# A change to a kernel

A Trainium2 kernel in raw Bass. Each change is traced through the code before it is run; then its result is given, and at the end why.

## The inputs

From the reference program:

~~~python
D_MODEL = 1024
BATCH = 1
SEQ = 256
DEPTH = 1
CHUNK = 64
EPS = 1e-6
GLA_HEADS = 4
GLA_DK = 64
GLA_DV = 128
GLA_GATE_RANK = 16
GLA_GATE_TAU = 16.0
GLA_GATE_BIAS_INIT = 2.0
ATT_HEADS = 8
ATT_DH = 64
N_BACK_CHUNKS = 8
BAND_CHUNKS = N_BACK_CHUNKS + 1
REL_CLIP = 256
MASK_VALUE = -1e30
N_EXPERTS = 32
TOP_K = 4
D_FF = D_MODEL
SWIGLU_ALPHA = 1.702
SWIGLU_LIMIT = 7.0
MOE_BLOCK = 256
GLA_QK_W = GLA_HEADS * GLA_DK
GLA_V_W = GLA_HEADS * GLA_DV
ATT_W = ATT_HEADS * ATT_DH
MIX_W = GLA_V_W + ATT_W
IN_SIZES = (GLA_QK_W, GLA_QK_W, GLA_V_W, GLA_GATE_RANK, GLA_V_W, ATT_W, ATT_W, ATT_W)
IN_W = sum(IN_SIZES)
IN_SPLITS = [int(s) for s in np.cumsum(IN_SIZES)[:-1]]
kernel_name = "hybrid_gla_bandattn_moe_block"
_drawn_inputs = setup_inputs
def setup_inputs(seed: int = 0) -> dict:
    key = jax.random.key(seed)
    ks = jax.random.split(key, 17)
    f32 = jnp.float32
    L, D = DEPTH, D_MODEL
    nrm = lambda k, shape, s: jax.random.normal(k, shape, f32) * s
    return {
        "x": nrm(ks[0], (BATCH, SEQ, D), 1.0),
        "norm1_g": 1.0 + nrm(ks[1], (L, D), 0.02),
        "w_in": nrm(ks[2], (L, D, IN_W), D ** -0.5),
        "gla_gate_up": nrm(ks[3], (L, GLA_GATE_RANK, GLA_QK_W), GLA_GATE_RANK ** -0.5),
        "gla_gate_bias": GLA_GATE_BIAS_INIT + nrm(ks[4], (L, GLA_QK_W), 0.1),
        "gla_norm_g": 1.0 + nrm(ks[5], (L, GLA_DV), 0.02),
        "q_norm_g": 1.0 + nrm(ks[6], (L, ATT_DH), 0.02),
        "k_norm_g": 1.0 + nrm(ks[7], (L, ATT_DH), 0.02),
        "rel_bias": nrm(ks[8], (L, ATT_HEADS, 2 * REL_CLIP + 1), 0.3),
        "w_out": nrm(ks[9], (L, MIX_W, D), MIX_W ** -0.5),
        "norm2_g": 1.0 + nrm(ks[10], (L, D), 0.02),
        "router_w": nrm(ks[11], (L, D, N_EXPERTS), D ** -0.5),
        "router_b": nrm(ks[12], (L, N_EXPERTS), 0.01),
        "moe_w_in": nrm(ks[13], (L, N_EXPERTS, D, 2 * D_FF), D ** -0.5),
        "moe_b_in": nrm(ks[14], (L, N_EXPERTS, 2 * D_FF), 0.01),
        "moe_w_out": nrm(ks[15], (L, N_EXPERTS, D_FF, D), D_FF ** -0.5),
        "moe_b_out": nrm(ks[16], (L, N_EXPERTS, D), 0.01),
    }
def setup_inputs(seed=0):
    import zlib
    import numpy as np
    out = dict(_drawn_inputs(seed))
    spreads = {}
    factors = {'q_norm_g': 3.012,
     'k_norm_g': 8.0,
     'moe_b_in': 8.0,
     'moe_b_out': 8.0,
     'gla_norm_g': 2.912,
     'router_b': 2.815}
    for name, (base, spread) in spreads.items():
        noise = np.random.default_rng([zlib.crc32(name.encode()), seed]).standard_normal(out[name].shape)
        drawn = base * np.exp(spread * noise) if base else spread * noise
        out[name] = __import__('jax').numpy.asarray(drawn.astype(out[name].dtype))
    for name, factor in factors.items():
        out[name] = (out[name] * factor).astype(out[name].dtype)
    return out
~~~

## The kernel

This version passes the check below. Parts that the changes do not touch are left out, as marked.

~~~python
import math
from contextlib import ExitStack
import concourse.bass as bass
from concourse import mybir
P = 128
D = 1024
S = 256
T = S // P
CHUNK = 64
NCH = S // CHUNK
KD = D // P
EPS = 1e-6
GH, GDK, GDV, GRANK, GTAU = 4, 64, 128, 16, 16.0
# ... lines 14 to 16 left out
NE, TOPK, F = 32, 4, 1024
ALPHA, LIMIT = 1.702, 7.0
SIG_LIMIT = 1.0 / (1.0 + math.exp(-ALPHA * LIMIT))
GROUP = 512
UNITS = 4
# ... lines 22 to 24 left out
PLACE = {g: i for i, g in enumerate(ORDER)}
GROUP_COL = (1552, 2064, 2576, 0, 512, 1040)
LR_COL = 1024
SLOTS = 64
ROUNDS = S // SLOTS
PAIRS = 2
EPI = 2 * PAIRS
ITERS = NE // EPI
SPARE_F = 2048
ROWS_IN, ROWS_OUT = 2, 4
# ... lines 35 to 59 left out
def build(nc, x, norm1_g, w_in, gla_gate_up, gla_gate_bias, gla_norm_g, q_norm_g, k_norm_g,
          rel_bias, w_out, norm2_g, router_w, router_b, moe_w_in, moe_b_in, moe_w_out,
          moe_b_out, out):
    with ExitStack() as ctx:
        def sb(name, shape, dt=F32):
            return ctx.enter_context(nc.sbuf_tensor(name, shape, dt))
        def sem(name):
            return ctx.enter_context(nc.semaphore(name))
        with nc.sbuf_tensor("below_area", [P, RING * CHUNK_F + T * D], F32):
            with nc.sbuf_tensor("mix_parts", [P, 15104], F32R) as mix_parts:
                mixes = mix_parts[:, :]
# ... lines 71 to 77 left out
        area = sb("area", [P, 15104])
        bias_parts = sb("bias_parts", [P, 3 * D], BF16)
        ident = sb("ident", [P, P])
        later = sb("later", [P, P])
        earlier = sb("earlier", [P, P], BF16)
# ... lines 83 to 88 left out
        slot_iota = slot_count[:, 1:]
# ... lines 90 to 95 left out
        stat = sb("stat", [P, 128])
        gates = sb("gates", [P, T, NE])
# ... lines 98 to 105 left out
        def part(base, off, *dims):
            n = 1
            for d in dims:
                n *= d
            v = base[:, off:off + n]
            if len(dims) == 1:
                return v
            names = "abc"[:len(dims)]
            return v.rearrange("p (%s) -> p %s" % (" ".join(names), " ".join(names)),
                               **{c: d for c, d in zip(names, dims)})
# ... lines 116 to 120 left out
        hT = part(area, 0, KD, S)
        mixT = hT
        proj = part(area, 2048, T, 6 * GROUP)
        proj_parts = mixes[:, 2048:2048 + T * 6 * GROUP]
        o = 8192
        gla_qT = part(area, o, 2, S)
        log_a = part(area, o + 512, T, S)
        decay_tok = part(area, o + 1024, T, S)
        k_dec = part(area, o + 1536, T, S)
        state = part(area, o + 2048, NCH, 2, S)
        x_squares = part(area, 2048, T, D)
        gla_o = part(area, o + 4096, T, GROUP)
        out_gate = part(area, o + 5120, T, GROUP)
        lrT = part(area, o + 6144, S)
        w_lr = part(area, o + 6400, KD, 32)
        gate_up = part(area, o + 4096, S)
        gate_bias = part(area, o + 4352, S)
        z = part(area, o + 4608, T, S)
        params = part(area, o + 6784, P)
        row_gains = area[32:36, o + 6656:o + 6912]
# ... lines 141 to 150 left out
        bias_staged = [part(area, o + 5632, D // 2).bitcast(BF16), part(spare, 5 * SPARE_F + D, D // 2).bitcast(BF16),
                       part(area, o + 5120, D // 2).bitcast(BF16)]
# ... lines 153 to 157 left out
        mix_high[6], mix_low[6] = part(mixes, 1024, 2, GROUP), part(mixes, o + 1024, 2, GROUP)
        mixT_high = part(mixes, 0, KD, S)
        mixT_low = part(mixes, o, KD, S)
        places = [ring[:, s, :] for s in range(RING)] + [part(area, 10240, CHUNK_F), part(area, 6144, CHUNK_F), over_acc]
        half_place = part(area, 0, CHUNK_F // 2)
        sig = part(area, 6144, 2, GROUP)
        actT = part(area, 6144, KD, P)
        lin_c = part(area, 7168, 2, GROUP)
        y_high, y_low = part(mixes, 7168, 2, GROUP), part(mixes, 8192, 2, GROUP)
        act_t = part(area, 8192, 2, GROUP)
        x1 = [part(area, at, T, GROUP) for at in (2048, 5120)]
        x1T = [part(area, at, KD, P) for at in (7168, 9216)]
# ... lines 170 to 178 stand in the diff
        route_tmp = part(area, 14976, T, NE)
        bank = [ctx.enter_context(nc.psum_tensor(f"bank{i}", [P, 512], F32)) for i in range(8)]
        g1_in, g1_turned, g1_ready = map(sem, ("g1_in", "g1_turned", "g1_ready"))
        x_in0, params_in, small_in, router_in, rel_in, bias_in = map(
            sem, ("x_in0", "params_in", "small_in", "router_in", "rel_in", "bias_in"))
# ... lines 184 to 193 left out
        pool_step, ident_ready, consts_ready, pads_ready = map(sem, ("pool_step", "ident_ready", "consts_ready", "pads_ready"))
        bias_step, bias_placed = map(sem, ("bias_step", "bias_placed"))
        vec_step = sem("vec_step")
        sq1, root1, rstd1 = map(sem, ("sq1", "root1", "rstd1"))
        router_scaled = sem("router_scaled")
        params_turned, gains_ready = map(sem, ("params_turned", "gains_ready"))
        hT_psum, hT_written, hT_high_ready, hT_low_ready = map(
            sem, ("hT_psum", "hT_written", "hT_high_ready", "hT_low_ready"))
        w_high_ready, w_low_ready, units_used = map(sem, ("w_high_ready", "w_low_ready", "units_used"))
        proj_ready = sem("proj_ready")
        lr_psum, lr_ready, z_psum, z_ready, abs_z, log_ready = map(sem, ("lr_psum", "lr_ready", "z_psum", "z_ready", "abs_z", "log_ready"))
        qk_squared, qk_summed, qk_root, qk_normed = map(sem, ("qk_squared", "qk_summed", "qk_root", "qk_normed"))
        qkT_psum, qkT_ready = map(sem, ("qkT_psum", "qkT_ready"))
        score_psum, score_ready, max_ready, exp_ready, prob_ready = map(
            sem, ("score_psum", "score_ready", "max_ready", "exp_ready", "prob_ready"))
        glaq_psum, glaq_ready = map(sem, ("glaq_psum", "glaq_ready"))
        rev_psum, rev_exp, kdec_ready = map(sem, ("rev_psum", "rev_exp", "kdec_ready"))
        probT_psum, probT_ready, probT_dve = map(sem, ("probT_psum", "probT_ready", "probT_dve"))
        u_psum, state_ready = map(sem, ("u_psum", "state_ready"))
        att_psum, att_ready = map(sem, ("att_psum", "att_ready"))
        gate_sig, gla_psum, gla_squared, gla_summed, gla_root, gla_normed = map(
            sem, ("gate_sig", "gla_psum", "gla_squared", "gla_summed", "gla_root", "gla_normed"))
        glaT_psum, glaT_ready = map(sem, ("glaT_psum", "glaT_ready"))
        mix_psum, x1_ready, rows_used, first_pick_ready = map(sem, ("mix_psum", "x1_ready", "rows_used", "first_pick_ready"))
        sq2, root2, rstd2 = map(sem, ("sq2", "root2", "rstd2"))
        mix_high_ready, mix_low_ready, mix_units_used = map(sem, ("mix_high_ready", "mix_low_ready", "mix_units_used"))
        att_low_ready, gla_low_ready, gate_applied = map(sem, ("att_low_ready", "gla_low_ready", "gate_applied"))
        sq2_bias, logitT_psum, logitT_ready = map(sem, ("sq2_bias", "logitT_psum", "logitT_ready"))
        x1T_psum, x1T_act, x1T_dve, logit_psum, top_ready, top_expd = map(
            sem, ("x1T_psum", "x1T_act", "x1T_dve", "logit_psum", "top_ready", "top_expd"))
        mask_ready, rank_psum, count_psum, slots_ready, flags_ready = map(
            sem, ("mask_ready", "rank_psum", "count_psum", "slots_ready", "flags_ready"))
        gated_ready, bias_pick_ready = map(sem, ("gated_ready", "bias_pick_ready"))
        chunks_used, route_ready, pack_psum, pack_ready, hidden_psum = map(
            sem, ("chunks_used", "route_ready", "pack_psum", "pack_ready", "hidden_psum"))
        lin_clipped, sig_ready, gate_ready, hidden_ready = map(
            sem, ("lin_clipped", "sig_ready", "gate_ready", "hidden_ready"))
# ... lines 231 to 237 stand in the diff
        def mix_weights(u):
            pair, dh = MIX_UNITS[u]
            return w_out_half[pair // 2][:, 2 * (pair % 2):2 * (pair % 2) + 2, dh * GROUP:(dh + 1) * GROUP]
        HT_ORDER = ((0, 0), (1, 0), (0, 1), (1, 1))
        HT_SPLIT_ORDER = ((0, 0), (0, 1), (1, 0), (1, 1))
# ... lines 243 to 250 left out
        def flag_column(quad, rnd):
            return (rnd - 1) * ITERS + quad
        def all_rounds(eng, run, last=None, more=None):
            for it in range(PLACED_ITERS):
                run(it, it, 0)
            with eng.Fori(PLACED_ITERS, ITERS - 1) as it:
                run(it, it, 0)
            run(ITERS - 1, ITERS - 1, 0)
            eng.wait_ge(flags_ready, 1)
            with eng.If(eng.value_load(flags[0:1, 24:25], min_val=0, max_val=1) != 0):
# ... lines 261 to 263 left out
                eng.reg_mov(done, ITERS)
                for rnd in range(1, ROUNDS):
                    with eng.Fori(0, ITERS) as quad:
                        col = eng.snap(quad + (rnd - 1) * ITERS)
                        flag = eng.value_load(flags[0:1, bass.ds(col, 1)], min_val=0, max_val=1)
                        with eng.If(flag != 0):
                            it = eng.snap(done, min_val=ITERS, max_val=ITERS * ROUNDS)
                            run(it, quad, rnd)
# ... lines 272 to 284 left out
        def _(sp):
# ... lines 286 to 291 left out
            def fill(buf, full, quad, c, piece=None, pieces=1):
                job, r = divmod(c, JOB_CHUNKS)
                if r < IN_CHUNKS:
                    k, e = divmod(r, 2)
                    rows = slice(k * ROWS_IN * P, (k + 1) * ROWS_IN * P)
                    src = moe_w_in[0, bass.ds(quad * EPI + 2 * job + e, 1), rows, :]
# ... lines 298 to 340 left out
            sp.dma_start(gate_bias, bass.AP(gla_gate_bias.tensor, gla_gate_bias.offset, [[0, P], [1, S]])).then_inc(small_in, 16)
# ... lines 342 to 454 left out
            def store_sums(more_follows):
                for n in range(0 if more_follows else 4):
                    sp.wait_ge(comb_added, 4 * PAIRS * ITERS - 3 + n)
# ... lines 458 to 506 left out
        def _(act):
            act.dma_start(params[0:8, :], norm1_g[0].rearrange("(k p) -> k p", p=P)).then_inc(g1_in, 16)
            units = [0]
            def high_parts(count):
                for n in range(units[0], units[0] + count):
                    at, i = divmod(n, UNITS)
                    g = ORDER[at]
                    act.wait_ge(w_in_full[g] if at else w_first_full[i], 16)
# ... lines 515 to 529 left out
            def project_out(g):
                at = PLACE[g]
                act.wait_ge(units_used, UNITS * (at + 1))
                for t in range(T):
                    act.activation(proj[:, t, g * GROUP:(g + 1) * GROUP], bank[4 + 2 * (at % 2) + t][:, :],
                                   ACT.Copy, scale=stat[:, t:t + 1]).then_inc(proj_ready, 1)
# ... lines 536 to 542 left out
            def roots(g):
                act.wait_ge(qk_summed, 2 * g + 2)
                act.activation(stat[:, 32 + 16 * g:48 + 16 * g], stat[:, 64 + 16 * g:80 + 16 * g], ACT.Sqrt,
                               bias=eps[:, 0:1], scale=1.0 / ADH).then_inc(qk_root, 1)
            def turned(n):
# ... lines 548 to 550 left out
                act.activation(dst[:, 2 * (n % 2):2 * (n % 2) + 2, :],
                               bank[(2, 3, 0, 1)[n]][:, :].rearrange("p (a b) -> p a b", a=2), ACT.Copy,
                               scale=gains[:, gain:gain + 1]).then_inc(qkT_ready, 1)
# ... lines 554 to 567 left out
            def mix_high_parts(count):
                for u in range(mix_units[0], mix_units[0] + count):
                    if u >= SPLITS:
                        act.wait_ge(mix_units_used, u - SPLITS + 1)
                    act.activation(mix_high[u], mix_weights(u), ACT.Copy).then_inc(mix_high_ready, 1)
                mix_units[0] += count
            def heads_mixed(n):
                act.wait_ge(att_psum, n + 1)
                act.activation(mixT_high[:, 4 + 2 * n:6 + 2 * n, :], bank[n][:, :].rearrange("p (a b) -> p a b", a=2),
                               ACT.Copy).then_inc(att_ready, 1)
# ... lines 578 to 589 left out
            act.activation(stat[:, 2:4], stat[:, 0:2], ACT.Sqrt, bias=eps[:, 0:1], scale=1.0 / D).then_inc(root1, 1)
# ... lines 591 to 595 left out
            act.activation(lrT, bank[0][:, 0:S], ACT.Copy).then_inc(lr_ready, 1)
# ... lines 597 to 606 left out
            act.activation(bias_staged[2][0:96, :], bias_raw[0:96, :], ACT.Copy).then_inc(bias_step, 1)
# ... lines 608 to 614 left out
            act.activation(bias_staged[1][0:96, :], bias_raw[0:96, :], ACT.Copy).then_inc(bias_step, 1)
            roots(1)
            act.wait_ge(abs_z, 1)
            act.activation(k_dec, decay_tok, ACT.Exp, scale=-1.0).then_inc(abs_z, 1)
# ... lines 619 to 628 left out
            act.activation(gla_qT, bank[2][:, :].rearrange("p (a b) -> p a b", a=2), ACT.Copy,
                           scale=GDK ** -0.5).then_inc(glaq_ready, 1)
            high_parts(1)
            act.wait_ge(rev_psum, 2)
            act.activation(decay_tok, bank[4][:, :].rearrange("p (t n) -> p t n", t=T), ACT.Exp,
                           scale=1.0 / GTAU).then_inc(rev_exp, 1)
            act.activation(stat[:, 24:32], bank[5][:, 0:8], ACT.Exp, scale=1.0 / GTAU).then_inc(rev_exp, 1)
# ... lines 636 to 670 left out
            act.activation(stat[:, 120:128], stat[:, 112:120], ACT.Sqrt, bias=eps[:, 0:1], scale=1.0 / GDV)\
# ... lines 672 to 675 left out
            for n in range(2):
                act.wait_ge(glaT_psum, n + 1)
                act.activation(mixT_high[:, 2 * n:2 * n + 2, :], bank[4 + n][:, :].rearrange("p (a b) -> p a b", a=2),
                               ACT.Copy, scale=gains[:, GN:GN + 1]).then_inc(glaT_ready, 1)
            mix_high_parts(2)
            def squares_of_x1(dh, t):
# ... lines 682 to 684 left out
                act.activation(squares2[2 * t + dh], x1[dh][:, t, :], ACT.Square,
                               accum_out=stat[:, 32 + 2 * dh + t:33 + 2 * dh + t]).then_inc(sq2, 1)
            def x1_turned(t, half):
                act.wait_ge(x1T_psum, 2 * t + half + 1)
                act.activation(x1T[t][:, 4 * half:4 * half + 4, :],
                               bank[2 + 2 * t + half][:, :].rearrange("p (a b) -> p a b", a=4), ACT.Copy).then_inc(x1T_act, 1)
            def root_of_x1(t):
                act.wait_ge(sq2, 2 * t + 2)
                act.wait_ge(sq2_bias, t + 1)
                act.activation(stat[:, 38 + t:39 + t], stat[:, 34 + t:35 + t], ACT.Sqrt, bias=stat[:, 36 + t:37 + t],
                               scale=1.0 / D).then_inc(root2, 1)
# ... lines 696 to 705 left out
            act.activation(x1T[1][:, 6:8, :], bank[7][:, 0:256].rearrange("p (a b) -> p a b", a=2), ACT.Copy)\
                .then_inc(x1T_act, 1)
            root_of_x1(1)
            for t in range(T):
                act.wait_ge(top_ready, t + 1)
                act.activation(top_exp[:, t, :], top_val[:, t, 0:TOPK], ACT.Exp, bias=stat[:, 4 + t:5 + t])\
                    .then_inc(top_expd, 1)
            def run(it, quad, rnd):
                for a in range(PAIRS):
                    j = it * PAIRS + a
                    for hf in range(2):
                        act.wait_ge(hidden_psum, 4 * j + 2 * hf + 1)
                        act.activation(sig[:, hf, :], bank[hf][:, :], ACT.Sigmoid, scale=ALPHA)\
                            .then_inc(sig_ready, 1)
                    for hf in range(2):
                        act.wait_ge(hiddenT_psum, 2 * j + hf + 1)
                        act.activation(actT[:, 4 * hf:4 * hf + 4, :],
                                       bank[4 + hf][:, :].rearrange("p (a b) -> p a b", a=4), ACT.Copy)\
# ... lines 724 to 733 stand in the diff
            steps = [0]
            def step(ins):
                steps[0] += 1
                ins.then_inc(vec_step, 1)
                dve.wait_ge(vec_step, steps[0])
# ... lines 739 to 742 left out
            def low_parts(count):
                for n in range(units[0], units[0] + count):
                    at, i = divmod(n, UNITS)
                    g = ORDER[at]
                    dve.wait_ge(w_high_ready, n + 1)
                    dve.tensor_tensor(w_low[n % SPLITS], w_buf[g][:, 2 * i:2 * i + 2, :], w_high[n % SPLITS],
                                      ALU.subtract)\
                        .then_inc(w_low_ready, 1)
                units[0] += count
            def hT_quarter(n):
# ... lines 753 to 755 left out
                dve.tensor_tensor(hT[:, 4 * half:4 * half + 4, t * P:(t + 1) * P],
                                  bank[2 * t + half][:, :].rearrange("p (c s) -> p c s", c=4),
                                  g.to_broadcast([P, 4, P]), ALU.mult).then_inc(hT_written, 1)
            def hT_low_part(n):
                half, t = HT_SPLIT_ORDER[n]
                dve.wait_ge(hT_high_ready, n + 1)
                at = slice(4 * half, 4 * half + 4), slice(t * P, (t + 1) * P)
                dve.tensor_tensor(hT_low[:, at[0], at[1]], hT[:, at[0], at[1]], hT_high[:, at[0], at[1]],
                                  ALU.subtract).then_inc(hT_low_ready, 1)
            def sums(g):
                for t in range(T):
                    dve.wait_ge(qk_squared, 2 * g + t + 1)
                    dve.tensor_reduce(stat[:, 64 + 16 * g + 8 * t:72 + 16 * g + 8 * t],
                                      square[:, t * GROUP:(t + 1) * GROUP].rearrange("p (h d) -> p h d", h=AH),
                                      AX, ALU.add).then_inc(qk_summed, 1)
            def normalise(g):
                dve.wait_ge(qk_root, g + 1)
                r = stat[:, 32 + 16 * g:48 + 16 * g]
                step(dve.reciprocal(r, r))
                for t in range(T):
                    v = proj[:, t, g * GROUP:(g + 1) * GROUP].rearrange("p (h d) -> p h d", h=AH)
                    rs = stat[:, 32 + 16 * g + 8 * t:40 + 16 * g + 8 * t].unsqueeze(2)
                    dve.tensor_tensor(v, v, rs.to_broadcast([P, AH, ADH]), ALU.mult).then_inc(qk_normed, 1)
            def add_bias(t):
                if t == 0:
                    for b in range(2):
                        dve.wait_ge(score_psum, b + 1)
                        dve.scalar_tensor_tensor(scores[0][:, b::2, :], bank[b][:, :].rearrange("p (a k) -> p a k", a=4),
                                                 ADH ** -0.5, rel[0][:, b::2, ::-1], ALU.mult, ALU.add)\
                            .then_inc(score_ready, 1)
                else:
                    for n in range(4):
                        b, half = n % 2, n // 2
                        dve.wait_ge(score_psum, 3 + n)
                        dve.scalar_tensor_tensor(scores[1][:, 4 * half + b:4 * half + b + 3:2, :],
                                                 bank[n][:, :].rearrange("p (a k) -> p a k", a=2),
                                                 ADH ** -0.5, rel[1][:, 4 * half + b:4 * half + b + 3:2, ::-1],
                                                 ALU.mult, ALU.add).then_inc(score_ready, 1)
            def maxima(t):
# ... lines 795 to 797 left out
                dve.tensor_scalar(m, m, -1.0, None, ALU.mult).then_inc(max_ready, 1)
# ... lines 799 to 824 left out
            dve.reciprocal(stat[:, 0:2], stat[:, 2:4]).then_inc(rstd1, 1)
# ... lines 826 to 862 left out
            dve.scalar_tensor_tensor(log_a, z, 0.0, decay_tok, ALU.min, ALU.subtract).then_inc(log_ready, 1)
# ... lines 864 to 905 left out
            def heads_low(n):
                dve.wait_ge(att_ready, n + 1)
                dve.tensor_tensor(mixT_low[:, 4 + 2 * n:6 + 2 * n, :], bank[n][:, :].rearrange("p (a b) -> p a b", a=2),
                                  mixT_high[:, 4 + 2 * n:6 + 2 * n, :], ALU.subtract).then_inc(att_low_ready, 1)
            heads_low(0)
            dve.wait_ge(gate_sig, 1)
            dve.tensor_tensor(out_gate, out_gate, proj[:, :, 5 * GROUP:6 * GROUP], ALU.mult).then_inc(gate_applied, 1)
# ... lines 913 to 931 left out
            for n in range(2):
                dve.wait_ge(glaT_ready, n + 1)
                dve.scalar_tensor_tensor(mixT_low[:, 2 * n:2 * n + 2, :],
                                         bank[4 + n][:, :].rearrange("p (a b) -> p a b", a=2), gains[:, GN:GN + 1],
                                         mixT_high[:, 2 * n:2 * n + 2, :], ALU.mult, ALU.subtract).then_inc(gla_low_ready, 1)
# ... lines 937 to 945 left out
            def inverse_root(t):
                dve.wait_ge(root2, t + 1)
                dve.reciprocal(stat[:, t:t + 1], stat[:, 38 + t:39 + t]).then_inc(rstd2, 1)
# ... lines 949 to 965 left out
            def first_scales(t):
                dve.tensor_scalar(stat[:, 4 + t:5 + t], top_val[:, t, 0:1], -1.0, None, ALU.mult).then_inc(top_ready, 1)
                dve.wait_ge(mask_ready, t + 1)
                step(dve.tensor_scalar(first_scale[:, t, :], mask[:, t, 0:2], stat[:, t:t + 1], None, ALU.mult))
            def pick_first(t):
                dve.wait_ge(rank_psum, t + 1)
                for e in range(2):
                    ins = dve.tensor_scalar(pick[0][:, t, e * SLOTS:(e + 1) * SLOTS], slot_count[:, 0:SLOTS],
                                            bank[4 + t][:, e:e + 1], first_scale[:, t, e:e + 1],
                                            ALU.is_equal, ALU.mult)
                ins.then_inc(route_ready if t else first_pick_ready, 1)
            def place_in_slots(t):
                dve.scalar_tensor_tensor(slot_of[:, t, 0, :], bank[4 + t][:, 0:NE], 1.0, mask[:, t, :], ALU.add, ALU.mult)\
                    .then_inc(slots_ready, 1)
            def pick_biases(a, quad):
                dve.tensor_scalar(bias_pick[a], expert_diff[:, :], pair_first[:, bass.ds(quad * PAIRS + a, 1)], None,
                                  ALU.is_equal).then_inc(bias_pick_ready, 1)
# ... lines 983 to 1006 left out
            def later_slots():
                for r in range(1, ROUNDS):
                    ins = dve.tensor_scalar(slot_of[:, :, r, :], slot_of[:, :, 0, :], -1.0 * SLOTS * r, None, ALU.add)
                step(ins)
            def find_rounds():
                dve.wait_ge(count_psum, 1)
                step(dve.tensor_reduce(counts[0:1, 32:40], bank[4][0:1, 64:64 + NE].rearrange("p (q e) -> p q e", e=EPI),
                                       AX, ALU.max))
                for r in range(1, ROUNDS):
                    dve.tensor_scalar(flags[0:1, flag_column(0, r):flag_column(0, r) + ITERS], counts[0:1, 32:40],
                                      float(SLOTS * r), None, ALU.is_gt)
                step(dve.tensor_reduce(counts[0:1, 40:41], counts[0:1, 32:40], AX, ALU.max))
                dve.tensor_scalar(flags[0:1, 24:25], counts[0:1, 40:41], float(SLOTS), None, ALU.is_gt)\
                    .then_inc(flags_ready, 1)
            def spread_gates():
                dve.wait_ge(top_expd, 2)
                step(dve.tensor_reduce(stat[:, 4:6], top_exp[:, :, :], AX, ALU.add))
                step(dve.reciprocal(stat[:, 4:6], stat[:, 4:6]))
                step(dve.tensor_tensor(top_exp[:, :, :], top_exp[:, :, :],
                                       stat[:, 4:6].unsqueeze(2).to_broadcast([P, T, TOPK]), ALU.mult))
                for t in range(T):
                    ins = dve.tensor_tensor(gated_hot[:, TOPK * t:TOPK * (t + 1), :], onehot[:, TOPK * t:TOPK * (t + 1), :],
                                            top_exp[:, t, :].unsqueeze(2).to_broadcast([P, TOPK, NE]), ALU.mult)
                step(ins)
                for t in range(T):
                    ins = dve.tensor_reduce(gates[:, t, :], gated_hot[:, TOPK * t:TOPK * (t + 1), :].rearrange("p k e -> p e k"),
# ... lines 1033 to 1045 stand in the diff
                ins.then_inc(gated_ready if gated else route_ready, 1)
            def packed(j, a):
                for n in range(2):
                    dve.wait_ge(pack_psum, 2 * j + n + 1)
                    g = gains[:, G2ROW + 4 * n:G2ROW + 4 * n + 4].unsqueeze(2)
                    dve.tensor_tensor(xeT[a][:, 4 * n:4 * n + 4, :], bank[6 + n][:, :].rearrange("p (c s) -> p c s", c=4),
                                      g.to_broadcast([P, 4, P]), ALU.mult).then_inc(pack_ready, 1)
            def hidden(j):
                for hf in range(2):
                    dve.wait_ge(hidden_psum, 4 * j + 2 * hf + 2)
                    dve.tensor_scalar(lin_c[:, hf, :], bank[2 + hf][:, :], 1.0 - LIMIT, 1.0 + LIMIT, ALU.max, ALU.min)\
                        .then_inc(lin_clipped, 1)
                    dve.wait_ge(sig_ready, 2 * j + hf + 1)
                    dve.wait_ge(lin_clipped, 2 * j + hf + 1)
                    dve.scalar_tensor_tensor(sig[:, hf, :], sig[:, hf, :], SIG_LIMIT, lin_c[:, hf, :], ALU.min, ALU.mult)\
                        .then_inc(gate_ready, 1)
# ... lines 1062 to 1074 stand in the diff
                    dve.wait_ge(comb_psum, 4 * j + n + 1)
                    v = acc[:, t, dh * GROUP:(dh + 1) * GROUP]
                    so_far = x1[dh][:, t, :] if static(j, 0) else v
                    dve.tensor_tensor(v, bank[4 + n][:, :], so_far, ALU.add).then_inc(comb_added, 1)
            def run(it, quad, rnd):
                j = it * PAIRS
                first = static(it, 0)
                if not first:
                    dve.wait_ge(comb_psum, 4 * j)
                    pick_biases(0, quad)
                if not first:
                    route(j, 0, quad, rnd, False)
                pick_biases(1, quad)
# ... lines 1088 to 1091 left out
                    find_rounds()
                route(j + 1, 1, quad, rnd, False)
                route(j, 0, quad, rnd, True)
                route(j + 1, 1, quad, rnd, True)
                if not first:
# ... lines 1097 to 1110 stand in the diff
            all_rounds(dve, run, last_sums, tell_result)
        @block.tensor
        def _(pe):
            def keep_warm(count):
                for n in range(count):
                    pe.matmul(bank[7][:, 0:P], ident[:, :], ident[:, :], start=True, stop=True)
# ... lines 1117 to 1119 left out
            pe.transpose(bank[6][:, 0:KD], params[0:KD, :], ident[0:KD, 0:KD]).then_inc(g1_turned, 1)
            keep_warm(4)
            def turn_x(n):
                half, t = HT_ORDER[n]
                pe.wait_ge(x_in[t], 16)
                for k in range(4 * half, 4 * half + 4):
                    ins = pe.transpose(bank[2 * t + half][:, (k % 4) * P:(k % 4 + 1) * P],
                                       acc[:, t, k * P:(k + 1) * P], ident[:, :])
# ... lines 1128 to 1157 left out
            def project(g, between):
                at = PLACE[g]
                if at >= 2:
                    pe.wait_ge(proj_ready, 2 * (at - 1))
                for i in range(UNITS):
                    n = at * UNITS + i
                    pe.wait_ge(w_low_ready, n + 1)
                    high, low = w_high[n % SPLITS], w_low[n % SPLITS]
                    for t in range(T):
                        for kk in range(2):
                            k = 2 * i + kk
                            for h, w in ((hT_high, high), (hT_high, low), (hT_low, high)):
                                ins = pe.matmul(bank[4 + 2 * (at % 2) + t][:, :], h[:, k, t * P:(t + 1) * P], w[:, kk, :],
# ... lines 1171 to 1243 left out
            def chunk_states():
# ... lines 1245 to 1247 left out
                for t in range(T):
                    for pr in range(2):
                        for c in range(2):
                            rows = slice(64 * c, 64 * c + 64)
# ... lines 1252 to 1256 left out
            def turn_probs(t, kt, banks):
                for h in range(AH):
                    ins = pe.transpose(bank[banks[h // 4]][:, (h % 4) * P:(h % 4 + 1) * P],
                                       scores[t][:, h, kt * P:(kt + 1) * P], ident[:, :])
# ... lines 1261 to 1298 left out
                if pr % 2:
                    ins.then_inc(att_psum, 1)
            def first_hidden_bias(n):
                pe.matmul(bank[n][:, :], bias_pick[0], bias_parts[:, n * GROUP:(n + 1) * GROUP],
                          start=True, stop=False, skip_group_check=True)
# ... lines 1304 to 1310 stand in the diff
            def mix_passes(u, t, rows):
                pair, dh = MIX_UNITS[u]
                for kk in rows:
                    k = 2 * pair + kk
                    for m, w in ((mixT_high, mix_high[u]), (mixT_high, mix_low[u]), (mixT_low, mix_high[u])):
# ... lines 1316 to 1329 left out
            def turn_x1(t, half):
                pe.wait_ge(x1_ready, 2 * t + half + 1)
                for k in range(4):
                    into = bank[7][:, (k - 2) * P:(k - 1) * P] if t and half and k > 1 else \
                        bank[2 + 2 * t + half][:, k * P:(k + 1) * P]
                    ins = pe.transpose(into, x1[half][:, t, k * P:(k + 1) * P], ident[:, :])
                ins.then_inc(x1T_psum, 1)
            def logits(t, half):
                for i in range(4):
                    k = 4 * half + i
                    ins = pe.matmul(bank[(6, 2)[t]][32 * i:32 * i + 32, 0:P], w_router[:, k, :], x1T[t][:, k, :],
                                    start=(half == 0), stop=(half == 1), skip_group_check=True)
# ... lines 1342 to 1347 left out
            def keep_idle_warm(count, into):
                for n in range(count):
                    pe.matmul(bank[into][:, 0:P], ident[:, :], ident[:, :], start=True, stop=True)
            def pack_first(t, columns):
                for c in columns:
                    rows, b = divmod(c, ROWS_IN)
                    at = (rows % 2) * ROWS_IN * P + b
                    ins = pe.matmul(bank[6 + c // 4][:, (c % 4) * P:(c % 4 + 1) * P],
                                    x1[rows // 2][:, t, at:at + ROWS_IN * P - 1:ROWS_IN], pick[0][:, t, :],
                                    start=(t == 0 and c % 4 == 0), stop=(t == 1), skip_group_check=True)
# ... lines 1358 to 1362 left out
            for h in range(GH):
                for t in range(T):
                    ins = pe.transpose(bank[4 + h // 2][:, (h % 2) * S + t * P:(h % 2) * S + (t + 1) * P],
                                       gla_o[:, t, h * GDV:(h + 1) * GDV], ident[:, :])
# ... lines 1367 to 1409 left out
            def pack(j, a, first):
# ... lines 1411 to 1413 left out
                for c in range(KD):
                    rows, b = divmod(c, ROWS_IN)
                    at = (rows % 2) * ROWS_IN * P + b
# ... lines 1417 to 1426 left out
            def row_arrived(it, c, b, count):
# ... lines 1428 to 1433 left out
                pieces = PIECES[c] if static(it, ITERS - 1) and c in PIECES else 1
# ... lines 1435 to 1449 left out
            def up(it, j, a, first):
# ... lines 1451 to 1459 left out
                for k in range(KD):
# ... lines 1461 to 1466 left out
                    for n in (0, 2, 1, 3):
                        for e in range(2):
                            f = b * 2 * F + n * GROUP
                            ins = pe.matmul(bank[n][64 * e:64 * e + 64, :], xeT[a][:, k, 64 * e:64 * e + 64],
                                            chunk(it, c + e)[:, f:f + GROUP],
                                            start=False, stop=(k == KD - 1), skip_group_check=True)
# ... lines 1473 to 1478 left out
            def turn(j, a, hf):
                pe.wait_ge(hidden_ready, 2 * j + hf + 1)
                for i in range(4):
                    ins = pe.transpose(bank[4 + hf][:, i * P:(i + 1) * P], act_t[:, hf, i::ROWS_OUT], ident[:, :])
                    if a == 1 and hf == 0 and i == 0:
                        ins.then_inc(chunks_used, 1)
                ins.then_inc(hiddenT_psum, 1)
# ... lines 1486 to 1492 stand in the diff
                if a:
                    pe.wait_ge(comb_added, 4 * j)
                for dh in range(2):
                    c0 = 2 * D + dh * GROUP
                    pe.matmul(bank[6 + dh][:, :], bias_pick[a], bias_parts[:, c0:c0 + GROUP],
                              start=True, stop=False, skip_group_check=True)
            def down(it, j, a, first):
                def slice_of(k, dh):
                    rows, b = divmod(k, ROWS_OUT)
                    c = a * JOB_CHUNKS + IN_CHUNKS + 2 * rows
                    for e in range(2):
# ... lines 1504 to 1506 left out
                        ins = pe.matmul(bank[6 + dh][64 * e:64 * e + 64, :], actT[:, k, 64 * e:64 * e + 64],
                                        weights[:, f:f + GROUP], start=False, stop=(k == KD - 1),
                                        skip_group_check=True)
# ... lines 1510 to 1515 left out
                for k in range(KD):
                    rows, b = divmod(k, ROWS_OUT)
                    if b == 0:
                        pe.wait_ge(hiddenT_ready, 2 * j + 1 + rows)
                    if k == 2:
                        turn(j, a, 1)
                    for e in range(2):
                        row_arrived(it, a * JOB_CHUNKS + IN_CHUNKS + 2 * rows + e, b, ROWS_OUT)
# ... lines 1524 to 1543 stand in the diff
                j = it * PAIRS
                if not first:
                    pack(j, 0, False)
                up(it, j, 0, first)
                pack(j + 1, 1, False)
                if not first:
# ... lines 1550 to 1582 left out
~~~

## The check

Each version is built for the chip and then run in the instruction-level simulator with its race detector on. The run must end, and the outputs must be finite and agree with the reference within bounds. A version can fail by a data race, a semaphore race, a deadlock, NaN or inf, wrong values, a read of memory that it has not written, or a refusal by the build. The simulator fills memory that was never written with NaN and refuses most reads of bytes that still belong to an earlier tile.

## Change 1, to the kernel above

~~~diff
--- before.py
+++ after.py
@@ -170,9 +170,11 @@
         logits_T = part(area, 4096, S)
         xeT = [part(area, at, KD, P) for at in (4096, 9216)]
         squares2 = [part(area, at, GROUP // 2).bitcast(BF16) for at in (14464, 14464, 14720, 4352)]
-        gather_high, gather_low = part(mixes, 14464, S), part(mixes, 14720, S)
+        gatherT = part(mixes, 14464, S)
+        slot_gate = [stat[:, 8 + i:9 + i] for i in range(PAIRS)]
+        pair_gates = [part(stat, 16 + 4 * i, T, 2) for i in range(PAIRS)]
         pick = [part(area, 3072 + 256 * i, T, P) for i in range(PAIRS)]
-        pick_gated = [part(area, 3584 + 256 * i, T, P) for i in range(PAIRS)]
+        hot_slots = [part(area, 3584 + 256 * i, T, P) for i in range(PAIRS)]
         bias_pick = [part(area, 14336 + 64 * i, 64).bitcast(BF16) for i in range(PAIRS)]
         onehot = part(area, 14464, T * TOPK, NE)
         gated_hot = part(area, 14720, T * TOPK, NE)
@@ -231,7 +233,7 @@
         hiddenT_psum, hiddenT_ready, gatherT_psum, gatherT_ready = map(
             sem, ("hiddenT_psum", "hiddenT_ready", "gatherT_psum", "gatherT_ready"))
         y_psum, y_ready, comb_psum, comb_added = map(sem, ("y_psum", "y_ready", "comb_psum", "comb_added"))
-        y_low_ready, gather_low_ready = map(sem, ("y_low_ready", "gather_low_ready"))
+        y_low_ready = sem("y_low_ready")
         G1, G2, GN, GQ, GK, G2ROW = 0, KD, 2 * KD, 2 * KD + 1, 2 * KD + 2, 2 * KD + 3
         block = ctx.enter_context(nc.Block())
         MIX_UNITS = ((2, 0), (2, 1), (3, 0), (3, 1), (0, 0), (1, 0), (0, 1), (1, 1))
@@ -724,10 +726,13 @@
                             .then_inc(hiddenT_ready, 1)
                         if hf == 0:
                             act.wait_ge(gatherT_psum, j + 1)
-                            act.activation(gather_high, bank[0][:, 0:S], ACT.Copy).then_inc(gatherT_ready, 1)
+                            act.activation(slot_gate[a], bank[0][:, S:S + 1], ACT.Copy).then_inc(gatherT_ready, 1)
+                            act.activation(gatherT, bank[0][:, 0:S], ACT.Copy).then_inc(gatherT_ready, 1)
                     for dh in range(2):
                         act.wait_ge(y_psum, 2 * j + dh + 1)
-                        act.activation(y_high[:, dh, :], bank[6 + dh][:, :], ACT.Copy).then_inc(y_ready, 1)
+                        act.wait_ge(gatherT_ready, 2 * j + 1)
+                        act.activation(y_high[:, dh, :], bank[6 + dh][:, :], ACT.Copy, scale=slot_gate[a])\
+                            .then_inc(y_ready, 1)
             all_rounds(act, run)
         @block.vector
         def _(dve):
@@ -1033,13 +1038,15 @@
                                       AX, ALU.add)
                 step(ins)
             def route(j, a, quad, rnd, gated):
+                if gated:
+                    dve.tensor_copy(pair_gates[a], gates[:, :, bass.ds(quad * EPI + 2 * a, 2)])
                 for e in range(2):
                     for t in range(T):
                         n = quad * EPI + 2 * a + e
                         at = slot_of[:, t, rnd, bass.ds(n, 1)]
                         if gated:
-                            ins = dve.tensor_scalar(pick_gated[a][:, t, e * SLOTS:(e + 1) * SLOTS], slot_iota[:, :],
-                                                    at, gates[:, t, bass.ds(n, 1)], ALU.is_equal, ALU.mult)
+                            ins = dve.tensor_scalar(hot_slots[a][:, t, e * SLOTS:(e + 1) * SLOTS], slot_iota[:, :],
+                                                    at, None, ALU.is_equal)
                         else:
                             ins = dve.tensor_scalar(pick[a][:, t, e * SLOTS:(e + 1) * SLOTS], slot_iota[:, :],
                                                     at, stat[:, t:t + 1], ALU.is_equal, ALU.mult)
@@ -1062,13 +1069,12 @@
                     dve.wait_ge(gate_ready, 2 * j + hf + 1)
                     dve.scalar_tensor_tensor(act_t[:, hf, :], bank[hf][:, :], LIMIT, sig[:, hf, :], ALU.min, ALU.mult)\
                         .then_inc(hidden_ready, 1)
-            def low_results(j):
-                dve.wait_ge(gatherT_ready, j + 1)
-                dve.tensor_tensor(gather_low, bank[0][:, 0:S], gather_high, ALU.subtract).then_inc(gather_low_ready, 1)
+            def low_results(j, a):
+                dve.wait_ge(gatherT_ready, 2 * j + 1)
                 for dh in range(2):
                     dve.wait_ge(y_ready, 2 * j + dh + 1)
-                    dve.tensor_tensor(y_low[:, dh, :], bank[6 + dh][:, :], y_high[:, dh, :], ALU.subtract)\
-                        .then_inc(y_low_ready, 1)
+                    dve.scalar_tensor_tensor(y_low[:, dh, :], bank[6 + dh][:, :], slot_gate[a], y_high[:, dh, :],
+                                             ALU.mult, ALU.subtract).then_inc(y_low_ready, 1)
             def combine(j):
                 for n in range(4):
                     dh, t = divmod(n, 2)
@@ -1097,14 +1103,14 @@
                     packed(j, 0)
                 hidden(j)
                 packed(j + 1, 1)
-                low_results(j)
+                low_results(j, 0)
                 combine(j)
                 hidden(j + 1)
                 if not static(it, ITERS - 1):
-                    low_results(j + 1)
+                    low_results(j + 1, 1)
                     combine(j + 1)
             def last_sums(more_follows):
-                low_results(PAIRS * ITERS - 1)
+                low_results(PAIRS * ITERS - 1, 1)
                 combine(PAIRS * ITERS - 1)
             def tell_result():
                 dve.drain().then_inc(result_ready, 1)
@@ -1304,7 +1310,7 @@
             def hidden_bias(j, a):
                 pe.wait_ge(bias_pick_ready, j + 1)
                 pe.wait_ge(hidden_ready, 2 * j)
-                pe.wait_ge(gather_low_ready, j)
+                pe.wait_ge(gatherT_ready, 2 * j)
                 for n in range(4):
                     pe.matmul(bank[n][:, :], bias_pick[a], bias_parts[:, n * GROUP:(n + 1) * GROUP],
                               start=True, stop=False, skip_group_check=True)
@@ -1486,7 +1492,12 @@
             def turn_gates(j, a):
                 pe.wait_ge(gated_ready, j + 1)
                 for t in range(T):
-                    ins = pe.transpose(bank[0][:, t * P:(t + 1) * P], pick_gated[a][:, t, :], ident[:, :])
+                    ins = pe.transpose(bank[0][:, t * P:(t + 1) * P], hot_slots[a][:, t, :], ident[:, :])
+                for e in range(2):
+                    of_e = slice(e * SLOTS, (e + 1) * SLOTS)
+                    for t in range(T):
+                        ins = pe.matmul(bank[0][of_e, S:S + 1], hot_slots[a][:, t, of_e], pair_gates[a][:, t, e:e + 1],
+                                        start=(t == 0), stop=(t == T - 1), skip_group_check=True)
                 ins.then_inc(gatherT_psum, 1)
             def out_bias(j, a):
                 pe.wait_ge(pack_ready, 2 * j + 4 if a == 0 else 2 * j + 2)
@@ -1524,20 +1535,17 @@
                     for dh in range(2):
                         slice_of(k, dh)
             def spread(j):
-                pe.wait_ge(gatherT_ready, j + 1)
-                pe.wait_ge(gather_low_ready, j + 1)
+                pe.wait_ge(gatherT_ready, 2 * j + 2)
                 for dh in range(2):
-                    pe.wait_ge(y_low_ready if dh else y_ready, 2 * j + 1 + dh)
+                    pe.wait_ge(y_ready, 2 * j + 1 + dh)
                     for t in range(T):
-                        tokens = slice(t * P, (t + 1) * P)
-                        ins = pe.matmul(bank[4 + 2 * dh + t][:, :], gather_high[:, tokens], y_high[:, dh, :],
+                        ins = pe.matmul(bank[4 + 2 * dh + t][:, :], gatherT[:, t * P:(t + 1) * P], y_high[:, dh, :],
                                         start=True, stop=False)
                         if dh == 0 and t == 0:
                             ins.then_inc(chunks_used, 1)
-                        pe.matmul(bank[4 + 2 * dh + t][:, :], gather_low[:, tokens], y_high[:, dh, :],
-                                  start=False, stop=False)
-                        pe.wait_ge(y_low_ready, 2 * j + 1 + dh)
-                        pe.matmul(bank[4 + 2 * dh + t][:, :], gather_high[:, tokens], y_low[:, dh, :],
+                    pe.wait_ge(y_low_ready, 2 * j + 1 + dh)
+                    for t in range(T):
+                        pe.matmul(bank[4 + 2 * dh + t][:, :], gatherT[:, t * P:(t + 1) * P], y_low[:, dh, :],
                                   start=False, stop=True).then_inc(comb_psum, 1)
             def run(it, quad, rnd):
                 first = static(it, 0)
~~~

### Trace

1. The hunks, in order.
- Views: `gather_high`, `gather_low` (area 14464, 14720) become one `gatherT` at 14464. `slot_gate` is stat columns 8 and 9, and `pair_gates` is stat 16:20 and 20:24. `pick_gated` becomes `hot_slots` on the same bytes.
- Semaphores: `gather_low_ready` goes.
- ACT `run`: two copies out of bank 0, each adding 1 to `gatherT_ready`; `y_high` is scaled by `slot_gate[a]` after a wait on 2j+1.
- DVE `route`: a copy into `pair_gates[a]`, and the gated pick becomes a 0/1 pick.
- DVE `low_results(j, a)`: no gather remainder; `y_low = bank*slot_gate - y_high`. Callers pass a.
- PE `hidden_bias`: waits for `gatherT_ready` 2j.
- PE `turn_gates`: four more matmuls into column 256 of bank 0.
- PE `spread`: new waits, and the high and low passes are split into two loops over t.

2. Views. The 256 columns of `gatherT` are 14464 to 14720, a subset of what the two old names held. Do stat 8:10 and 16:24 hold anything live? Printed late uses are 0:2, 4:6, 32 to 39 and 112:128; 24:32 is the chunk decay. Uses in the omitted lines cannot be seen, and no printed line of the expert phase touches 8:10 or 16:24.

3. Counts on `gatherT_ready`. Job j adds 2: `slot_gate` brings it to 2j+1, `gatherT` to 2j+2. For j=0 the waits are 1, 1 and 2; for j=7, 15, 15 and 16; for j=15, 31, 31 and 32. Can the second copy's increment meet a wait meant for the first? Both come from the ACT queue, which the Trainium skill gives as strict FIFO, and the `slot_gate` copy is issued first. The value 2j+1 therefore stands for `slot_gate`, and 2j+2 for both.

4. ACT reading its own write: `scale=slot_gate[a]` needs a semaphore on the same engine, since the skill reports a stale read of an accumulator output used as the next scale. `act.wait_ge(gatherT_ready, 2 * j + 1)` supplies it.

5. `route(gated)`. The copy reads `gates`, `[P, 2, 2]`, at offset quad*4+2a, and `gates` was closed by `step(ins)`. PE reads `pair_gates` after `gated_ready` j+1, whose increment sits on the fourth pick behind the copy in DVE's FIFO. Can the next trip overwrite it while PE still reads? DVE begins a later trip with `dve.wait_ge(comb_psum, 4 * j)`, reached only after the previous trip's two spreads, which follow `turn_gates` through `gatherT_ready`. No overwrite is possible while it is in use.

6. `turn_gates`. The weights `hot_slots[a][:, t, of_e]` are 128 by 64, and the moving operand is `[128, 1]`, both fp32 in SBUF. The output is partitions 0–63 or 64–127 at column 256. `start` at t=0 clears bits over quadrants 0–1 or 2–3 of bank 0 and leaves the transposed data in columns 0:256 alone; t=1 then adds. For a slot, the sum over tokens is the single token's gate. The increment is on the last matmul, and matmuls complete in order. The values are right.

7. `hidden_bias(j)` writes bank 0. The removed wait was for DVE's `gather_low` read, which no longer exists. Bank 0's last readers for job j-1 are the two ACT copies, total 2j, which is the value waited on; `act_t` is covered by `hidden_ready` 2j.

8. `low_results`. One PSUM input (bank 6+dh), a `[P, 1]` SBUF scalar and an SBUF tensor: legal operands. It waits for `gatherT_ready` 2j+1 and `y_ready` 2j+dh+1. Algebraically `y_low` is the scaled y less its rounded part. `slot_gate[a]` is next written two jobs later, behind PE's `spread(j)`, which waited for `y_low_ready` 2j+2.

9. `spread`, old order. For dh=1 the first wait was `pe.wait_ge(y_low_ready if dh else y_ready, 2 * j + 1 + dh)`, that is `y_low_ready` 2j+2, before any matmul of dh=1. Which accesses did that wait cover? The dh=1 outputs are banks 4+2+0=6 and 4+2+1=7. Those banks hold the down result: bank 6 for dh=0, bank 7 for dh=1. DVE reads bank 7 for `y_low[:, 1, :]` and signals `y_low_ready` 2j+2 at its end.

10. `spread`, new order, j=0. PE waits for `gatherT_ready` 2 and `y_ready` 1, writes banks 4 and 5 (high), waits for `y_low_ready` 1, and writes banks 4 and 5 (low). At dh=1 it waits for `y_ready` 2, writes bank 6 with `start=True`, then bank 7 with `start=True`, and only then waits for `y_low_ready` 2.
- Bank 6: ACT's read is covered by `y_ready` 1, DVE's by `y_low_ready` 1. Safe.
- Bank 7: ACT's read is covered by `y_ready` 2. DVE's read begins only after `dve.wait_ge(y_ready, 2)`, the same value PE waits for. Both are released together.

11. Does another line order that DVE read before PE's write of bank 7? `gatherT_ready` comes from ACT. `y_low_ready` 1 is DVE's previous instruction. `comb_psum` runs from PE to DVE, and DVE is still ahead of `combine(j)`. PE has only the bank 6 matmul in front, which gives delay but no ordering. Nothing closes it. The matmul overwrites all 512 columns of bank 7 while `scalar_tensor_tensor` reads them, the same bank and all four quadrants.

12. A middle job, j=7: `y_ready` 16 releases both sides and `y_low_ready` 16 comes too late. For j=15 the values are 32 and 32. The pair is unordered in every job.

13. The remaining counts: `comb_psum` still rises in the order 4j+1 to 4j+4 for banks 4, 5, 6, 7, as `combine` expects. No cycle arises from the new waits.

14. Forecast: the unordered PE write and DVE read of bank 7 come first, in job 0, on every schedule; a collision or spoilt `y_low` would only follow from it. The other new accesses close. The race detector should report a data race on bank 7.

Verdict before the run: it fails with a data race (chance of passing: 4 in 100).

### Result

The version failed with a data race.

~~~text
PsumBankConflict: PSUM bank conflict (core 0): PE WRITE(bank7) and the earlier DVE READ(bank7) both use PSUM bank 7, partitions 0-31, and nothing orders them: the earlier instruction is DVE instruction #188 and engine PE is only synchronized with DVE instructions through #187.
Prior Instruction I-2310 : DVE TensorScalarPtr wait:S[y_ready]>=2 out=[dt.float32r@mix_parts_set+8704:[[15104, 128], [1, 512]]] in=[dt.float32@bank7_set:[[512, 128], [1, 512]], dt.float32@stat_set+8:[[128, 128], [1, 1]], dt.float32r@mix_parts_set+7680:[[15104, 128], [1, 512]]] op0=AluOpType.mult reverse0=False op1=AluOpType.subtract reverse1=False apply_transpose=False is_tensor_scalar_addr=False is_scalar_tensor_tensor=True is_tensor_tensor_scan=False negate_second_output=False  update:S[y_low_ready]++1
Current Instruction I-4252 :  PE Matmult out=[dt.float32@bank7_set:[[512, 128], [1, 512]]] in=[dt.float32r@mix_parts_set+7680:[[15104, 128], [1, 512]], dt.float32r@mix_parts_set+14592:[[15104, 128], [1, 128]]] start_tensor_calc=True stop_tensor_calc=False tile_size=(128, 128) tile_position=(0, 0) 
~~~

## Trying a fix

Steps 10 to 12 found this. DVE #188, released by `y_ready` 2, is the job 0 read of bank 7; PE's I-4252 is the bank 7 `gatherT` matmul, synchronized only through #187, the bank 6 read. For dh=1, PE needs `y_low_ready` 2j+2 before its first matmul.

~~~diff
--- before.py
+++ after.py
@@ -1538,5 +1538,5 @@
                 pe.wait_ge(gatherT_ready, 2 * j + 2)
                 for dh in range(2):
-                    pe.wait_ge(y_ready, 2 * j + 1 + dh)
+                    pe.wait_ge(y_low_ready if dh else y_ready, 2 * j + 1 + dh)
                     for t in range(T):
                         ins = pe.matmul(bank[4 + 2 * dh + t][:, :], gatherT[:, t * P:(t + 1) * P], y_high[:, dh, :],
~~~

At dh=1, PE now holds both high matmuls until DVE has read bank 7. DVE itself waited for `y_ready` 2j+2, so ACT's read and `y_high` are covered too. DVE reaches `y_low_ready` 2j+2 without needing either spread matmul of dh=1, so no cycle arises. The count and the gate algebra are unchanged. What remains is a later-job fault, such as stat columns used in omitted lines, or an error in values that the first stop hid. Chance of passing: 88 in 100.

The patched version passed the check.

The run confirms that the race on bank 7 is gone in the simulator; the patched version was not run on a chip. The patch cures it with more order than needed. "PE needs `y_low_ready` 2j+2 before its first matmul" is false: that matmul writes bank 6, whose readers are done, and only bank 7's needs the wait. Given up is the overlap of that matmul with DVE's bank 7 read. At dh=1 the later `pe.wait_ge(y_low_ready, 2 * j + 1 + dh)` is now redundant.

## Why change 1 failed

The deciding rule, in the message and the Trainium skill's PSUM page, is that accesses by two engines to one bank and quadrant must be ordered. Before the change, `pe.wait_ge(y_low_ready if dh else y_ready, 2 * j + 1 + dh)` protected these lines. A chip would be harmed where the accesses overlap: `PSUM_COLLISION` and wrong reads, or `y_low` made from overwritten data (not run).

The trace in hindsight. The forecast was right, and by the real cause. Steps 9 to 11 decided it, and they hold: step 9 found what the old wait covered, step 10 put both parties behind one value of `y_ready`, and step 11 found no other ordering. Step 2 left stat 8:10 and 16:24 open because of left-out lines. The patched version's pass shows no clash there in the simulator, and none in the new gate matmuls or in the two increments per job on `gatherT_ready`. The trace named no second fault, and the run showed none.

To carry over. When a wait is moved later or swapped for an earlier semaphore where PSUM banks are reused, list every reader of each bank written before the new wait. A wait on the value that also releases another engine's read does not order that read.
